# A change to a kernel

A Trainium2 kernel in raw Bass. Each change is traced through the code before it is run; then its result is given, and at the end why.

## The inputs

From the reference program:

~~~python
D_MODEL = 1024
BATCH = 1
SEQ = 256
DEPTH = 2
GLA_HEADS = 4
GLA_DK = 64
GLA_DV = 128
GLA_RANK = 16
GLA_TAU = 16.0
GLA_CHUNK = 64
DIFF_HEADS = 4
DIFF_DH = 64
DIFF_DV = 2 * DIFF_DH
Q_BLOCK = 128
REL_BUCKETS = 32
REL_MAX_DIST = 128
N_GROUPS = 4
EXPERTS_PER_GROUP = 8
N_EXPERTS = N_GROUPS * EXPERTS_PER_GROUP
TOP_K = 2
D_EXPERT = D_MODEL // 2
RMS_EPS = 1e-6
GLA_QK_W = GLA_HEADS * GLA_DK
GLA_V_W = GLA_HEADS * GLA_DV
DIFF_QK_W = DIFF_HEADS * 2 * DIFF_DH
DIFF_V_W = DIFF_HEADS * DIFF_DV
IN_SPLITS = (GLA_QK_W, GLA_QK_W, GLA_V_W, GLA_V_W, GLA_RANK, GLA_RANK,
             DIFF_QK_W, DIFF_QK_W, DIFF_V_W, D_MODEL, D_MODEL)
D_IN = GLA_QK_W * 2 + GLA_V_W * 2 + GLA_RANK * 2 + DIFF_QK_W * 2 + DIFF_V_W + D_MODEL * 2
GRID_W = 64
CTX_LEN = 256
HEAD_DIM = 128
A_HEADS = 4
A_KV_HEADS = 2
B_HEADS = 4
B_KV_HEADS = 2
Q_WIDTH = (A_HEADS + B_HEADS) * HEAD_DIM
KV_WIDTH = 2 * (A_KV_HEADS + B_KV_HEADS) * HEAD_DIM
BLOCK = 128
WINDOW = 128
ROPE_THETA = 10000.0
def setup_inputs(seed=0):
    out = dict(first_inputs(seed))
    for name, value in second_inputs(seed + 1).items():
        if name != "x":
            out[name + "_2"] = value
    return out
def setup_inputs(seed=0):
    import zlib
    import numpy as np
    out = dict(_drawn_inputs(seed))
    spreads = {}
    factors = {'b_ada': 2.966,
     'gla_b_up': 6.078,
     'gla_norm_g': 4.025,
     'diff_qnorm_g': 8.0,
     'diff_knorm_g': 8.0,
     'diff_lambda': 5.177,
     'diff_subnorm_g': 3.345,
     'b_router_group': 8.0,
     'b_router_expert': 7.818,
     'norm_g_2': 3.335,
     'q_norm_g_2': 8.0,
     'k_norm_g_2': 8.0,
     'sink_2': 8.0,
     'ffn_conv_b_2': 5.972}
    for name, (base, spread) in spreads.items():
        noise = np.random.default_rng([zlib.crc32(name.encode()), seed]).standard_normal(out[name].shape)
        drawn = base * np.exp(spread * noise) if base else spread * noise
        out[name] = __import__('jax').numpy.asarray(drawn.astype(out[name].dtype))
    for name, factor in factors.items():
        out[name] = (out[name] * factor).astype(out[name].dtype)
    return out
~~~

## The kernel

This version passes the check below. Parts that the changes do not touch are left out, as marked.

~~~python
import math
from contextlib import ExitStack
import numpy as np
import concourse.bass as bass
from concourse import mybir
F32 = mybir.dt.float32
I32 = mybir.dt.int32
F32R = mybir.dt.float32r
ALU = mybir.AluOpType
ACT = mybir.ActivationFunctionType
AXX = mybir.AxisListType.X
D = 1024
# ... lines 13 to 15 left out
NOV = 7
# ... lines 17 to 28 left out
CONST_COLS = {}
def constants():
# ... lines 31 to 54 left out
    pos = np.stack([tok // 64, tok % 64]).astype(np.float32)
# ... lines 56 to 58 left out
    out, at = [], 0
# ... lines 60 to 74 left out
        self.sem, self.by, self.n, self.at = sem, by, 0, {}
    def inc(self, *name):
        self.n += self.by
        if name:
            self.at[name] = self.n
        return self.sem, self.by
# ... lines 81 to 89 left out
        self.at[name] = self.n
# ... lines 91 to 93 left out
        self.bufs, self.where, self.ends, self.before = bufs, {}, {}, {}
# ... lines 95 to 97 left out
    def turn(self, *name, among=None):
        among = among or tuple(range(len(self.bufs)))
        n = self.n.get(among, 0)
        i = among[n % len(among)]
        self.n[among] = n + 1
        assert name not in self.held and (COUNTING[0] or name in self.ends), name
        self.before[name], self.held[i], self.where[name] = self.held[i], name, i
        return self.free(*name)
# ... lines 106 to 115 left out
    def until(self, name, steps, *step):
        self.ends[name] = steps, step
# ... lines 118 to 123 left out
class Lane:
    def __init__(self, op):
        self.op, self.seen = op, {}
    def wait_ge(self, sem, value):
        if sem is not None and value > self.seen.get(id(sem), 0):
            self.op.wait_ge(sem, value)
            self.seen[id(sem)] = value
    def part(self):
# ... lines 132 to 140 left out
    def wait_ge(self, sem, value):
        return self
# ... lines 143 to 150 left out
def v3(ap, n):
    return ap.rearrange("p (k t) -> p k t", k=n)
# ... lines 153 to 156 left out
def sl(k, n=256):
    return slice(k * n, (k + 1) * n)
def build(nc, A, out):
    CST_W = sum(w for _, w in CONST_COLS.values())
    with ExitStack() as ctx:
# ... lines 162 to 168 left out
        def in_turn(bufs):
            turns.append(Turns(bufs))
            return turns[-1]
# ... lines 172 to 176 left out
        cst = sb("cst", [128, CST_W])
        def C(name, a=0, b=None):
            at, w = CONST_COLS[name]
            return cst[:, at + a:at + (w if b is None else b)]
        ident = C("ident")
# ... lines 182 to 199 left out
        AR, ARr = both("AR", ARN)
        crep = sb("crep", [128, 512])[:, :]
        modrow = sb("modrow", [128, 512])[:, :]
        ps = [ctx.enter_context(nc.psum_tensor(f"ps{i}", [128, 512], F32)) for i in range(8)]
        acc = ps[4:8]
# ... lines 205 to 209 left out
        def small(n):
            a = sm_at[0]
            sm_at[0] += n
            assert sm_at[0] <= 512
            return smal[:, a:a + n]
        def area(at=0, top=ARN):
            here = [at]
            def take(n, rounded=False):
                a = here[0]
                here[0] += n
                assert here[0] <= top, here[0]
                return (AR[:, a:a + n], ARr[:, a:a + n]) if rounded else AR[:, a:a + n]
            return take
        q_cst0, q_cst, q_c, q_tab = steps("d_cst0", 16), steps("d_cst", 16), steps("d_c", 16), steps("d_tab", 16)
# ... lines 224 to 229 left out
        pe_pro, dve_pro, act_pro = steps("pe_pro"), steps("dve_pro"), steps("act_pro")
# ... lines 231 to 234 left out
        pe_moe, dve_moe, act_moe = steps("pe_moe"), steps("dve_moe"), steps("act_moe")
# ... lines 236 to 239 left out
        bank = in_turn(ps[0:4])
# ... lines 241 to 258 left out
        def unit_parts(name):
            _, of, k, w, sel, _ = units[place[name]]
# ... lines 261 to 270 left out
        def act_units(act, upto):
            while hi_at[0] < min(upto, len(units)):
                name, of, k, w, sel, _ = units[hi_at[0]]
# ... lines 274 to 278 left out
                act.op.activation(hi, raw, ACT.Copy).then_inc(*act_hi.inc(*name))
                his.until(name, pe_unit, *name)
        def low_part(lane, name, of, k, w, sel, count):
            hi, lo = unit_parts(name)
            lane.wait_ge(*act_hi[name])
            lane.op.tensor_tensor(lo, sel(chunk(of, k, w)), hi.bitcast(F32), ALU.subtract).then_inc(*count.inc(*name))
# ... lines 285 to 294 left out
                    low_part(pool, name, of, k, w, sel, pool_lo)
        def mm(pe, out_, lhsT, rhs, start, stop, **kw):
            return pe.op.matmul(out_, lhsT, rhs, start=start, stop=stop, **kw)
        def mm3(pe, out_, a, b, start, stop, **kw):
# ... lines 299 to 304 stand in the diff
                unit((*name, m), name, 8, 256, lambda v, m=m: v[:, :, m * 128:(m + 1) * 128], by)
        def sp_tm(sp, name, W, a0, by):
            load(sp, name, by_rows(W[:, a0:a0 + 256]), 8, 256)
            for m in range(2):
# ... lines 309 to 338 left out
        for src, names in ((A["b_ada"].rearrange("l (r p) -> (l r) p", p=128), [(f"ba{l}", 48) for l in range(2)]),
# ... lines 340 to 350 left out
            n, at = 0, nrow
# ... lines 352 to 354 left out
            while at < nrow:
                r, m = at % 128, min(nrow - at, 128 - at % 128)
                row_src.append((at // 128, r, m, src[n:n + m, :]))
                n, at = n + m, at + m
# ... lines 359 to 365 left out
        def sp_prologue(sp):
            for n, src in enumerate((A["c"][0, :], A["c_2"][0, :], A["c_ctx_2"])):
                sp.op.dma_start(crow[n * 8:(n + 1) * 8, :], r128(src)).then_inc(*q_c.inc("all"))
            load(sp, ("x",), A["x"][0].rearrange("(j p) d -> p j d", p=128), 2, 1024)
        def small_rows(eng, first):
            q = q_rows0 if first else q_rows
            for j, r, m, src in row_src:
                if (j == 0) != first:
                    continue
                if src.shape[1] == 64:
                    for h in range(2):
                        eng.op.dma_start(cols[r:r + m, j * 128 + 64 * h:j * 128 + 64 * h + 64], src).then_inc(*q.inc("all"))
                else:
                    eng.op.dma_start(cols[r:r + m, j * 128:(j + 1) * 128], src).then_inc(*q.inc("all"))
        def act_prologue(act):
            act.op.dma_start(cst[:, 0:512], A["cst"][:, 0:512]).then_inc(*q_cst0.inc("all"))
            small_rows(act, True)
            act.op.dma_start(relb[:, :], A["rel_bias"]).then_inc(*q_tab.inc("all"))
            act.op.dma_start(ohb, A["onehot"]).then_inc(*q_tab.inc("all"))
            act.wait_ge(*dve_pro["ccol"])
            act.op.activation(ctanh, ccol, ACT.Tanh, scale=0.5).then_inc(*act_pro.inc("ctanh"))
# ... lines 387 to 489 left out
        MODS = [(A["w_ada"][l], f"ba{l}", 0, l * 48) for l in range(2)]
# ... lines 491 to 541 left out
        def dve_mods_turn(dve):
            if mod_row["dve"]:
                n, r = mod_row["dve"]
                mod_row["dve"] = None
                _, bname, _, at = MODS[n]
# ... lines 547 to 572 left out
        def pe_means(pe, tag, mat, kn, n, sq):
            pe.wait_ge(*(q_cst0 if mat == "m1024" else q_cst)["all"])
# ... lines 575 to 585 left out
        class Rstd:
# ... lines 587 to 592 left out
            def pe_stats(self, pe):
                pe.wait_ge(*self.banks.turn("norm", self.tag))
                b = self.banks["norm", self.tag]
                for k in range(8):
                    pe.wait_ge(*act_norm[self.squared(k)])
                    for j in range(2):
                        a = k * 256 + j * 128
                        t = mm(pe, b[:, j:j + 1], self.sq[:, a:a + 128], C("m1024", 0, 1), k == 0 and j == 0, k == 7,
                               skip_group_check=True)
# ... lines 602 to 607 left out
            def dve_diagonal(self, dve):
# ... lines 609 to 611 left out
                for j in range(2):
                    dve.op.tensor_scalar(diag[:, j * 128:(j + 1) * 128], ident, self.st[:, j:j + 1], None,
                                         ALU.mult).then_inc(*dve_norm.inc(self.tag, "diagonal"))
            def pe_spread(self, pe):
                pe.wait_ge(*self.banks.turn("spread", self.tag))
                pe.wait_ge(*q_cst0["all"])
                pe.wait_ge(*dve_norm[self.tag, "diagonal"])
                mm(pe, self.rs, C("ones"), diag[:, :], True, True).then_inc(*pe_norm.inc(self.tag, "spread"))
                self.banks.until(("spread", self.tag), *self.until)
        class NormMod:
            def __init__(self, tag, src, ready, dst, g, scale, shift, mod, sq, split=False):
                self.tag, self.src, self.ready, self.dst, self.g = tag, src, ready, dst, g
                self.scale, self.shift, self.mod, self.sq, self.split = scale, shift, mod, sq, split
                self.coef = small(8)
# ... lines 626 to 633 left out
            def act_apply(self, act, between=lambda k: None):
                act.wait_ge(*dve_norm[self.tag, "coef"])
                for k in range(8):
                    between(k)
                    act.wait_ge(*dve_norm[self.tag, "scaled", k])
                    act.op.activation(self.full[:, sl(k)], self.full[:, sl(k)], ACT.Identity, scale=self.coef[:, k:k + 1],
                                      bias=self.shift[:, k:k + 1]).then_inc(*act_norm.inc(self.tag, "out", k))
                    if self.split and k:
                        self.act_high(act, k - 1)
                if self.split:
                    self.act_high(act, 7)
# ... lines 645 to 654 stand in the diff
                self.dve_apply(dve, gap)
            def dve_coef(self, dve):
                dve.wait_ge(*dve_mod[self.mod])
                dve.op.scalar_tensor_tensor(self.coef, self.scale, 1.0, self.g, ALU.add, ALU.mult).then_inc(*dve_norm.inc(self.tag, "coef"))
            def dve_apply(self, dve, gap=0):
                self.dve_scale(dve)
                dve_mods(dve, gap)
# ... lines 662 to 670 left out
            def dve_low(self, dve, k):
                dve.wait_ge(*act_norm[self.tag, "high", k])
                dve.op.tensor_tensor(XL[:, sl(k)], self.sq[:, sl(k)], XH[:, sl(k)].bitcast(F32),
                                     ALU.subtract).then_inc(*dve_norm.inc(self.tag, "low", k))
            def done(self, k):
                return dve_norm[self.tag, "low", k] if self.split else act_norm[self.tag, "out", k]
        def act_halves(act, tag, hi, src, ready, n=8):
            for k in range(n):
                act.wait_ge(*ready(k))
                act.op.activation(hi[:, sl(k)], src[:, sl(k)], ACT.Copy).then_inc(*act_norm.inc(tag, "high", k))
        def dve_halves(dve, tag, hi, lo, src, n=8):
            for k in range(n):
                dve.wait_ge(*act_norm[tag, "high", k])
                dve.op.tensor_tensor(lo[:, sl(k)], src[:, sl(k)], hi[:, sl(k)].bitcast(F32),
                                     ALU.subtract).then_inc(*dve_norm.inc(tag, "low", k))
# ... lines 686 to 946 left out
        def pe_gla_out(pe, l, m, u):
# ... lines 948 to 955 left out
            for half in range(2):
                c = 2 * j + half
                for d in range(2):
# ... lines 959 to 962 left out
                    t = mm(pe, bo[:, c * 64:(c + 1) * 64], m.st[d][f][r0:r0 + 64, n * 128:(n + 1) * 128],
                           m.qd[d][r0:r0 + 64, f * 256 + c * 64:f * 256 + (c + 1) * 64], False, half == 1,
                           skip_group_check=True)
# ... lines 966 to 1109 left out
        def dve_branch(dve, l, m, which, g):
            gate = m.ga[g if which == "a" else 4 + g]
# ... lines 1112 to 1378 left out
        def dve_half(dve, tag, hi, lo, src, k):
            dve.wait_ge(*act_norm[tag, "high", k])
            dve.op.tensor_tensor(lo[:, sl(k)], src[:, sl(k)], hi[:, sl(k)].bitcast(F32), ALU.subtract).then_inc(*dve_norm.inc(tag, "low", k))
        def stages(n, parts, gap):
            for u in range(n + len(parts) - 1):
                for i, part in enumerate(parts):
                    if 0 <= u - i < n:
                        if i == len(parts) - 1:
                            gap(u - i)
                        part(u - i)
        class Moe:
            pass
        def moe_bufs(l):
            m = Moe()
            m.xtok, m.sq = area(3072)(2048), area(9472)(2048)
            m.cs = small(16)
            m.coef, m.shift, m.wsh = small(8), mods[:, l * 48 + 24:l * 48 + 32], AR[:, 11520:11808]
            take = area(5120, ARN - 2048)
            m.rs, m.rsh = take(2), take(36)
            m.lg = take(72)
            m.goh, m.ex = take(8), take(8)
            m.gmx, m.gmi, m.m1x, m.m1i, m.m2x, m.m2i = (take(2) for _ in range(6))
            m.ngm, m.gs, m.pg, m.e2, m.g1, m.g2 = (take(2) for _ in range(6))
# ... lines 1402 to 1415 stand in the diff
        def row_pairs(w):
            return w.rearrange("(p k) f -> p (k f)", k=2).rearrange("p (o f) -> p o f", o=1)
        def by_twos(ap, k, at=0):
            a = at + k // 2 * 256 + k % 2
            return ap[:, a:a + 255:2]
        def sp_moe(sp, l):
# ... lines 1422 to 1439 left out
            with sp.op.If(flag > 0):
                part = sp.part()
                for j in range(NOV):
                    part.wait_ge(*dve_over[l]["ints"])
                    part.wait_ge(*(pe_over[l]["scatter", j - 1] if j else pe_moe["scatter", l, 15]))
                    e = part.op.value_load(ints[0:1, l * 16 + j:l * 16 + j + 1], min_val=0, max_val=31)
                    for n in range(6):
                        W, r = (W1, n) if n < 4 else (W2, n - 4)
                        src = W[bass.ds(e, 1), r * 256:(r + 1) * 256, :].rearrange("o (p k) f -> p (o k) f", p=128)
                        part.op.dma_start(v3(slot_at[2 + n][0], 2), src).then_inc(*q_over[l].inc("w", j, n))
                over_end(part, l)
        def over_end(part, l):
            part.wait_ge(*pe_over[l]["scatter", NOV - 1])
        def wr3(l):
            return wr[:, l * 288:(l + 1) * 288].rearrange("p (k f) -> p k f", k=8)
        def dve_router_weights(dve, l, m):
            w = wr3(l)
            dve.wait_ge(*q_sml["all"])
# ... lines 1458 to 1460 left out
            dve.op.tensor_tensor(v3(m.wsh, 8), w, m.shift[:, :, None].broadcast_to([128, 8, 36]), ALU.mult).then_inc(*dve_moe.inc("wsh", l))
            dve.wait_ge(*dve_moe.now())
            dve.op.tensor_tensor(w, w, m.coef[:, :, None].broadcast_to([128, 8, 36]), ALU.mult).then_inc(*dve_moe.inc("wr", l))
        def pe_router_shift(pe, l, m):
            pe.wait_ge(*bank.turn("shift", l))
            pe.wait_ge(*q_sml["all"])
# ... lines 1467 to 1478 left out
        def pe_tokens(pe, l, m, g):
            if g == 0:
                pe.wait_ge(*hbank.turn("router", l))
# ... lines 1482 to 1495 left out
        def pe_stats(pe, l, m, g):
            r = hbank["router", l]
            for k in (2 * g, 2 * g + 1):
                pe.wait_ge(*act_moe["sq", l, k])
                for j in range(2):
                    a = k * 256 + j * 128
                    t = mm(pe, r[:, 72 + j:73 + j], m.sq[:, a:a + 128], C("m1024", 0, 1), False, k == 7, skip_group_check=True)
            t.then_inc(*pe_moe.inc("stats", l, g))
        def act_tokens(act, l, m, g):
            for k in (2 * g, 2 * g + 1):
                act.wait_ge(*dve_mix["x", l, k])
                act.op.activation(m.sq[:, sl(k)], xT[:, sl(k)], ACT.Square).then_inc(*act_moe.inc("sq", l, k))
            if g == 3:
                act.wait_ge(*pe_moe["stats", l, 3])
                act.op.activation(m.rs, hbank["router", l][:, 72:74], ACT.Sqrt, bias=eps[:, 0:1]).then_inc(*act_moe.inc("root", l))
            act.wait_ge(*pe_moe["xtok", l, g])
            act.op.activation(m.xtok.rearrange("p (j k c) -> p k j c", j=2, k=8)[:, 2 * g:2 * g + 2],
                              bank["xtok", l, g][:, :].rearrange("p (k j c) -> p k j c", k=2, j=2),
                              ACT.Copy).then_inc(*act_moe.inc("xtok", l, g))
        def dve_router_shift(dve, l, m):
            dve.wait_ge(*pe_moe["shift", l])
            dve.op.tensor_copy(m.rsh, bank["shift", l][:, 0:36]).then_inc(*dve_moe.inc())
            dve.op.tensor_copy(m.cs.rearrange("p (i n odd) -> p i odd n", i=2, odd=2),
                               bank["shift", l][:, 64:80].rearrange("p (i odd n) -> p i odd n", i=2, odd=2)).then_inc(*dve_moe.inc("shift", l))
# ... lines 1520 to 1525 stand in the diff
            pe.wait_ge(*dve_moe["sel", l])
            b = bank["places", l]
            s3 = v3(m.sel, 2)
            mm(pe, b[:, 0:32], C("before"), s3[:, 0, :], True, True)
            mm(pe, b[:, 32:64], C("ones"), s3[:, 0, :], True, False)
            mm(pe, b[:, 32:64], C("before"), s3[:, 1, :], False, True).then_inc(*pe_moe.inc("places", l))
            bank.until(("places", l), dve_moe, "pos", l)
            pe.wait_ge(*bank.turn("count", l))
            b = bank["count", l]
            mm(pe, b[:, 0:32], C("ones"), s3[:, 0, :], True, False)
            mm(pe, b[:, 0:32], C("ones"), s3[:, 1, :], False, True).then_inc(*pe_moe.inc("count", l))
            bank.until(("count", l), dve_moe, "cnt", l)
        def act_router(act, l, m):
            act_tokens(act, l, m, 3)
            lg3 = v3(m.lg, 2)
            act.wait_ge(*dve_moe["ngm", l])
            for j in range(2):
                act.op.activation(m.ex[:, j * 4:j * 4 + 4], lg3[:, j, 0:4], ACT.Exp, bias=m.ngm[:, j:j + 1],
                                  accum_out=m.gs[:, j:j + 1]).then_inc(*act_moe.inc("gs", l, j))
            if l == 1:
                for k in range(0, 8, 2):
                    act.wait_ge(*pe_pro["ctx", k])
                    act.op.activation(hcT[:, k * 256:k * 256 + 512], bank["ctx", k][:, :], ACT.Copy).then_inc(*act_pro.inc("ctx", k))
            act.wait_ge(*dve_moe["e2", l])
            act.op.activation(m.e2, m.e2, ACT.Exp).then_inc(*act_moe.inc("e2", l))
        def dve_first_max(dve, src3, n, oh3, mx, mi):
# ... lines 1552 to 1557 left out
            dve.op.tensor_tensor(oh3, src3, over(mx), ALU.is_equal).then_inc(*dve_moe.inc())
            dve.wait_ge(*dve_moe.now())
            dve.op.scalar_tensor_tensor(oh3, oh3, -64.0, both_("iota"), ALU.mult, ALU.add).then_inc(*dve_moe.inc())
# ... lines 1561 to 1563 left out
            dve.op.tensor_tensor(oh3, both_("iotam"), over(mi), ALU.is_equal).then_inc(*dve_moe.inc())
            dve.wait_ge(*dve_moe.now())
        def dve_router(dve, l, m):
            lg3, g3, m3 = v3(m.lg, 2), v3(m.goh, 2), v3(m.ml, 2)
            b = hbank["router", l]
            dve.wait_ge(*act_moe["root", l])
# ... lines 1570 to 1577 left out
            dve.op.tensor_scalar(m.goh, m.goh, 1.0, BIG, ALU.subtract, ALU.mult).then_inc(*dve_moe.inc())
# ... lines 1579 to 1587 left out
            dve.op.tensor_tensor(m.e2, m.m2x, m.m1x, ALU.subtract).then_inc(*dve_moe.inc("e2", l))
            dve.wait_ge(*act_moe["gs", l, 1])
            dve.op.reciprocal(m.pg, m.gs).then_inc(*dve_moe.inc())
            dve.wait_ge(*act_moe["e2", l])
# ... lines 1592 to 1596 left out
            dve.op.scalar_tensor_tensor(m.pos, b[:, 0:64], 1024.0, m.sel, ALU.add, ALU.mult).then_inc(*dve_moe.inc())
            dve.wait_ge(*dve_moe.now())
            dve.op.tensor_scalar(m.pos, m.pos, 1024.0, None, ALU.subtract).then_inc(*dve_moe.inc("pos", l))
        def dve_gates(dve, l, m):
# ... lines 1601 to 1604 left out
            gt3 = v3(m.gate, 2)
            for j in range(2):
                dve.op.tensor_scalar(gt3[:, j, :], v3(m.o1, 2)[:, j, :], m.g1[:, j:j + 1], None, ALU.mult).then_inc(*dve_moe.inc())
            dve.wait_ge(*dve_moe.now())
            for j in range(2):
                dve.op.scalar_tensor_tensor(gt3[:, j, :], v3(m.o2, 2)[:, j, :], m.g2[:, j:j + 1], gt3[:, j, :], ALU.mult,
                                            ALU.add).then_inc(*dve_moe.inc("gate", l))
        def dve_blocks(dve, l, m):
# ... lines 1613 to 1620 left out
            dve.op.tensor_tensor_scan(m.cum, C("ones", 0, 32), m.nb, 0.0, ALU.mult, ALU.add).then_inc(*dve_moe.inc())
            dve.wait_ge(*dve_moe.now())
            dve.op.tensor_copy(ints[0:1, l * 16 + 15:l * 16 + 16], m.cum[0:1, 31:32]).then_inc(*dve_moe.inc("flag", l))
        def pe_gather(pe, l, m, p, between=lambda: None):
            P3, G3 = m.P["P", l, p]
            pe.wait_ge(*dve_moe["P", l, p])
            pe.wait_ge(*act_moe["xtok", l, 3])
            for k4 in range(2):
                if k4:
                    between()
                pe.wait_ge(*bank.turn("xg", l, p, k4))
                b = bank["xg", l, p, k4]
                for k in range(4):
                    for j in range(2):
                        t = mm(pe, b[:, k * 128:(k + 1) * 128], by_twos(m.xtok, 4 * k4 + k, j * 1024), P3[:, j, :], j == 0, j == 1)
                t.then_inc(*pe_moe.inc("xg", l, p, k4))
# ... lines 1637 to 1644 stand in the diff
        def act_gather(act, l, m, p):
            act.wait_ge(*m.x.turn("x", l, p))
            act.wait_ge(*dve_moe["shift", l])
            act.wait_ge(*pe_moe["xg", l, p, 0])
            for k in range(4):
                act.op.activation(m.x["x", l, p][:, k * 128:(k + 1) * 128], bank["xg", l, p, 0][:, k * 128:(k + 1) * 128], ACT.Identity,
# ... lines 1651 to 1662 stand in the diff
                    dve.op.tensor_scalar(P3[:, j, c], C("iota"), p3[:, j, at], m.rs[:, j:j + 1], ALU.is_equal,
                                         ALU.mult).then_inc(*dve_moe.inc("P", l, p))
            if p == 0:
                dve_gates(dve, l, m)
            dve.wait_ge(*dve_moe["gate", l])
# ... lines 1668 to 1675 stand in the diff
            dve.wait_ge(*m.x.free("x", l, p))
            dve.wait_ge(*dve_moe["shift", l])
            dve.wait_ge(*pe_moe["xg", l, p, 1])
            for k in range(4, 8):
                c = slice((k - 4) * 128, (k - 3) * 128)
                dve.op.tensor_scalar(m.x["x", l, p][:, k * 128:(k + 1) * 128], bank["xg", l, p, 1][:, c], m.cs[:, k:k + 1],
                                     m.cs[:, 8 + k:9 + k], ALU.mult, ALU.add).then_inc(*dve_moe.inc("xg", l, p))
        def pe_up(pe, l, m, p):
# ... lines 1684 to 1692 stand in the diff
                        pe.wait_ge(*landed(name))
                        t = mm(pe, bank["up", l, p, half][64 * e:64 * e + 64, :], x3[:, k, 64 * e:64 * e + 64],
                               chunk(name, 2, 1024)[:, k % 2, half * 512:(half + 1) * 512], k == 0, k == 7)
                        if k % 2 and half:
# ... lines 1697 to 1701 left out
        def act_up(act, l, m, p):
            act.wait_ge(*m.th.turn("th", l, p))
            act.wait_ge(*pe_moe["w1", l, 2 * p + 1, 3])
            act.op.activation(m.th["th", l, p], bank["up", l, p, 0][:, :], ACT.Tanh, scale=0.5).then_inc(*act_moe.inc("th", l, p))
        def dve_up(dve, l, m, p):
            t = m.th["th", l, p]
            dve.wait_ge(*act_moe["th", l, p])
# ... lines 1709 to 1711 left out
        def pe_turn(pe, l, m, p):
# ... lines 1713 to 1717 left out
            m.th.until(("th", l, p), pe_moe, "turn", l, p)
# ... lines 1719 to 1723 left out
        def pe_down(pe, l, m, p):
            h3 = v3(m.h["h", l, p], 4)
            for half in range(2):
                pe.wait_ge(*bank.turn("down", l, p, half))
            pe.wait_ge(*dve_moe["turn", l, p])
            for k in range(4):
                for half in range(2):
                    for e in range(2):
                        name = ("w2", l, 2 * p + e, k // 2)
                        pe.wait_ge(*landed(name))
                        t = mm(pe, bank["down", l, p, half][64 * e:64 * e + 64, :], h3[:, k, 64 * e:64 * e + 64],
                               chunk(name, 2, 1024)[:, k % 2, half * 512:(half + 1) * 512], k == 0, k == 3)
                        if k % 2 and half:
                            t.then_inc(*pe_moe.inc(*name))
# ... lines 1738 to 1752 stand in the diff
                hbank.until((name, n), *evac(n))
# ... lines 1754 to 1767 stand in the diff
        def pe_moe_all(pe, l, m):
            pe_gather(pe, l, m, 0)
            for p in range(NE // 2):
                pe_up(pe, l, m, p)
# ... lines 1772 to 1785 left out
            with pe.op.If(flag > 0):
                pe_over_all(pe.part(), l, m)
# ... lines 1788 to 1806 left out
        def dve_moe_all(dve, l, m):
# ... lines 1808 to 1821 left out
            with dve.op.If(flag > 0):
                dve_over_all(dve.part(), l, m)
            g2 = mods[:, l * 48 + 40:l * 48 + 48]
            dve.wait_ge(*pe_moe["scatter", l, NE // 2 - 1])
            for k in range(8):
# ... lines 1827 to 1833 stand in the diff
            ind3, gt3, prod3, p13 = v3(m.ind, NOV), v3(m.gate, 2), v3(m.prod, 2), v3(m.p1, 2)
            dve.wait_ge(*pe_moe["scatter", l, NE // 2 - 1])
            for j in range(NOV):
                dve.op.tensor_scalar(ind3[:, j, :], m.cum, float(j), None, ALU.is_le).then_inc(*D_.inc())
# ... lines 1838 to 1844 left out
            dve.op.tensor_tensor(m.off, m.cp, C("iota", 0, NOV), ALU.subtract).then_inc(*D_.inc())
# ... lines 1846 to 1848 left out
            dve.op.tensor_scalar(m.p1, m.pos, 1024.0, None, ALU.add).then_inc(*D_.inc())
            dve.wait_ge(*D_.now())
            dve.op.tensor_copy(ints[0:1, l * 16:l * 16 + NOV], m.ejc[0:1, :]).then_inc(*D_.inc("ints"))
            for j in range(NOV):
                two = slice(2 * j, 2 * j + 2)
                dve.op.tensor_scalar(m.oh, C("iota", 0, 32), m.ej[:, j:j + 1], None, ALU.is_equal).then_inc(*D_.inc())
# ... lines 1855 to 1860 left out
                dve.op.tensor_tensor(prod3, gt3, ohb_, ALU.mult).then_inc(*D_.inc())
# ... lines 1862 to 1865 left out
            for j in range(NOV):
                if j:
                    dve.wait_ge(*pe_over[l]["scatter", j - 1])
                for t_ in range(2):
                    at = slice(2 * j + t_, 2 * j + t_ + 1)
                    dve.op.tensor_scalar(P3[:, t_, 0:64], C("iota"), m.pj[:, at], m.rs[:, t_:t_ + 1], ALU.is_equal,
                                         ALU.mult).then_inc(*D_.inc())
                    dve.op.tensor_scalar(G3[:, t_, 0:64], C("iota"), m.pj[:, at], m.gj[:, at], ALU.is_equal,
                                         ALU.mult).then_inc(*D_.inc("P", j))
                dve.wait_ge(*pe_over[l]["GT", j])
                for k in range(8):
                    dve.op.tensor_scalar(xv[:, k * 64:(k + 1) * 64], ps[0][:, k * 64:(k + 1) * 64], m.cs[:, k:k + 1],
                                         m.cs[:, 8 + k:9 + k], ALU.mult, ALU.add).then_inc(*D_.inc("xg", j))
                dve.wait_ge(*act_over[l]["th", j])
# ... lines 1880 to 1883 left out
                dve.op.tensor_copy(hv[:, 0:256], ps[0][:, 0:256]).then_inc(*D_.inc("turn", j))
                dve.wait_ge(*pe_over[l]["down", j])
                dve.op.tensor_copy(yv[0:64, 512:1024], ps[3][0:64, :]).then_inc(*D_.inc("y", j))
            over_end(dve, l)
        def act_over_all(act, l, m):
            P3, G3, xv, gv, tv, hv, yv = over_bufs(m)
            for j in range(NOV):
                act.wait_ge(*pe_over[l]["GT", j])
                act.op.activation(gv[0:64, :], ps[1][0:64, 0:256], ACT.Copy).then_inc(*act_over[l].inc("GT", j))
                act.wait_ge(*pe_over[l]["up", j])
                act.op.activation(tv[0:64, :], ps[2][0:64, :], ACT.Tanh, scale=0.5).then_inc(*act_over[l].inc("th", j))
                act.wait_ge(*pe_over[l]["down", j])
                act.op.activation(yv[0:64, 0:512], ps[2][0:64, :], ACT.Copy).then_inc(*act_over[l].inc("y", j))
            over_end(act, l)
        def pe_over_all(pe, l, m):
            P3, G3, xv, gv, tv, hv, yv = over_bufs(m)
            x3, h3 = v3(xv[:, 0:512], 8), v3(hv[:, 0:256], 4)
            slot = [v3(slot_at[2 + n][0], 2) for n in range(6)]
            for j in range(NOV):
                pe.wait_ge(*dve_over[l]["P", j])
# ... lines 1904 to 1908 left out
                t.then_inc(*pe_over[l].inc("GT", j))
                pe.wait_ge(*dve_over[l]["xg", j])
# ... lines 1911 to 1926 left out
                for d in range(8):
                    t = mm(pe, acc[d // 2][:, sl(d % 2)], yv[0:64, d * 128:(d + 1) * 128], gv[0:64, :], False, False,
                           skip_group_check=True)
# ... lines 1930 to 2175 left out
        def dve_attend(dve, m):
            scale = 128.0 ** -0.5
            def logits(u):
# ... lines 2179 to 2192 left out
                else:
                    dve.op.tensor_reduce(st_[:, 0:1], b[:, :], AXX, ALU.max).then_inc(*dve_att.inc())
                    dve.wait_ge(*dve_att.now())
                    dve.op.tensor_scalar(st_[:, 0:1], st_[:, 0:1], -scale, None, ALU.mult).then_inc(*dve_att.inc("amax", u))
# ... lines 2197 to 2218 left out
        def pe_out(pe, l, hi):
            for c in range(2):
                for j in range(2):
                    pe.wait_ge(*bank.turn("out", l, c, j))
                for k in range(8):
# ... lines 2224 to 2228 left out
                    for j in range(2):
# ... lines 2230 to 2234 left out
                        if (c, k, j) == (1, 6, 0):
                            t.then_inc(*pe_ffn.inc("half", l))
# ... lines 2237 to 2252 left out
        class PostNorm:
            def __init__(self, tag, order, y, summed, banks, g, gate, mod):
                self.tag, self.order, self.y, self.summed, self.banks = tag, order, y, summed, banks
                self.g, self.gate, self.mod = g, gate, mod
                take = area(8724)
                self.tok, self.sq = take(2048), take(2048)
                self.parts, self.rs, self.coef = small(4), small(2), small(8)
# ... lines 2260 to 2263 left out
            def act(self, act, done=0):
# ... lines 2265 to 2268 left out
                act.op.activation(self.rs, self.rs, ACT.Sqrt, bias=eps[:, 0:1], scale=1.0 / 1024).then_inc(*act_norm.inc(self.tag, "root"))
                act.wait_ge(*dve_norm[self.tag, "rstd"])
                for j, c in ((0, 0), (0, 1), (1, 1)):
                    act.op.activation(self.half(j, c), self.y(j, c)[:, :], ACT.Copy, scale=self.rs[:, j:j + 1]).then_inc(*act_norm.inc(self.tag, "copied", j, c))
            def half(self, j, c):
                return self.tok[:, j * 1024 + c * 512:j * 1024 + (c + 1) * 512]
# ... lines 2275 to 2280 stand in the diff
                        pe.wait_ge(*count[tuple(step)])
                    pe.wait_ge(*self.banks.turn("back", self.tag, k))
                    for j in range(2):
                        t = pe.op.transpose(self.banks["back", self.tag, k][:, j * 128:(j + 1) * 128],
                                            self.tok[:, j * 1024 + k * 128:j * 1024 + (k + 1) * 128], ident)
                    t.then_inc(*pe_norm.inc(self.tag, "back", k))
                    self.banks.until(("back", self.tag, k), dve_norm, self.tag, "x", k)
            def dve(self, dve):
                dve.wait_ge(*dve_mod[self.mod])
                dve.op.tensor_tensor(self.coef, self.gate, self.g, ALU.mult).then_inc(*dve_norm.inc())
                dve.wait_ge(*act_norm[self.tag, "sq"])
                p2 = v3(self.parts, 2)
# ... lines 2293 to 2296 left out
                dve.op.tensor_scalar(self.half(1, 0), self.y(1, 0)[:, :], self.rs[:, 1:2], None, ALU.mult).then_inc(*dve_norm.inc(self.tag, "copied", 1, 0))
                for k in range(8):
                    dve.wait_ge(*pe_norm[self.tag, "back", k])
                    dve.op.scalar_tensor_tensor(xT[:, sl(k)], self.banks["back", self.tag, k][:, 0:256], self.coef[:, k:k + 1],
# ... lines 2301 to 2501 left out
        def sp_output(sp):
            for j in range(2):
                sp.wait_ge(*dve_ffn["final", j, 1])
                sp.op.dma_start(out[0, j * 128:(j + 1) * 128, :], ot[:, j * 1024:(j + 1) * 1024]).then_inc(*q_out.inc("all"))
            sp.wait_ge(*q_out["all"])
# ... lines 2507 to 2513 left out
        norm1, normA, normF = [], [], []
# ... lines 2515 to 2555 left out
            sp_output(sp)
        def pe_program(pe):
            pe_prologue(pe)
            norm1[0].pe(pe)
            pe_mods(pe, 8)
# ... lines 2561 to 2567 stand in the diff
            pe_heads(pe, att, normA[0])
# ... lines 2569 to 2581 stand in the diff
        def act_program(act):
            act_prologue(act)
            for l in range(2):
                norm1[l].act_stats(act)
                if l == 0:
                    act_table(act)
                if l == 0:
                    act.wait_ge(*q_scr["all"])
                    norm1[0].act_apply(act, lambda k: act_units(act, k // 2 - 1))
                else:
                    act_units(act, ahead(("qk", 1, 0, 0)))
                    norm1[1].act_apply(act)
# ... lines 2594 to 2596 left out
            act_heads(act, att, normA[0])
# ... lines 2598 to 2668 left out
        def _(eng):
            sp_program(Lane(eng))
        @block.tensor
        def _(eng):
            pe_program(Lane(eng))
        @block.scalar
        def _(eng):
            act_program(Lane(eng))
        @block.vector
        def _(eng):
            dve_program(Lane(eng))
        @block.gpsimd
        def _(eng):
# ... lines 2682 to 2706 left out
~~~

## The check

Each version is built for the chip and then run in the instruction-level simulator with its race detector on. The run must end, and the outputs must be finite and agree with the reference within bounds. A version can fail by a data race, a semaphore race, a deadlock, NaN or inf, wrong values, a read of memory that it has not written, or a refusal by the build. The simulator fills memory that was never written with NaN and refuses most reads of bytes that still belong to an earlier tile.

## Change 1, to the kernel above

~~~diff
--- before.py
+++ after.py
@@ -299,6 +299,13 @@
             mm(pe, out_, a[0], b[1], start, False, **kw)
             mm(pe, out_, a[1], b[0], False, False, **kw)
             return mm(pe, out_, a[0], b[0], False, stop, **kw)
+        def pe_busy(pe, banks, n, *name):
+            pe.wait_ge(*q_cst0["all"])
+            pe.wait_ge(*banks.turn("busy", *name))
+            for _ in range(n):
+                t = mm(pe, banks[("busy", *name)][:, :], C("ones"), cst[:, 0:512], True, True)
+            t.then_inc(*pe_pro.inc("busy", *name))
+            banks.until(("busy", *name), pe_pro, "busy", *name)
         def sp_fm(sp, name, W, a0, by):
             load(sp, name, by_rows(W[:, a0:a0 + 256]), 8, 256)
             for m in range(2):
@@ -645,10 +652,14 @@
             def act_high(self, act, k):
                 act.wait_ge(*act_norm[self.tag, "out", k])
                 act.op.activation(XH[:, sl(k)], self.sq[:, sl(k)], ACT.Copy).then_inc(*act_norm.inc(self.tag, "high", k))
-            def pe(self, pe, gap=0):
+            def pe(self, pe, gap=0, busy=0):
                 self.r.pe_stats(pe)
+                if busy:
+                    pe_busy(pe, bank, 1, self.tag, "diagonal")
                 self.r.pe_spread(pe)
                 pe_mods(pe, gap)
+                if busy > 1:
+                    pe_busy(pe, bank, busy, self.tag, "applied")
             def dve(self, dve, gap=0):
                 self.r.dve_diagonal(dve)
                 self.dve_coef(dve)
@@ -1402,14 +1413,15 @@
             m.ml, m.o1, m.o2 = take(64), take(64), take(64)
             m.gate, m.sel, m.pos = take(64), take(64), take(64)
             m.cnt, m.nb, m.cum = take(32), take(32), take(32)
-            Pb, Gb, GT = take(512), take(512), take(512)
+            Pb, Gb, (GT, GTr) = take(512), take(512), take(512, True)
             m.P = in_turn([(v3(Pb[:, n * 256:(n + 1) * 256], 2), v3(Gb[:, n * 256:(n + 1) * 256], 2)) for n in range(2)])
-            m.GT = in_turn([GT[:, n * 256:(n + 1) * 256] for n in range(2)])
-            xg, th, hb, ysb = take(2048), take(1024), take(1024), take(2048)
+            m.GT = in_turn([(GT[:, n * 256:(n + 1) * 256], GTr[:, n * 256:(n + 1) * 256]) for n in range(2)])
+            m.gp = in_turn([small(1) for _ in range(2)])
+            xg, th, hb, ysb = take(2048), take(1024), take(1024), take(2048, True)
             m.x = in_turn([xg[:, n * 1024:(n + 1) * 1024] for n in range(2)])
             m.th = in_turn([th[:, n * 512:(n + 1) * 512] for n in range(2)])
             m.h = in_turn([hb[:, n * 512:(n + 1) * 512] for n in range(2)])
-            m.y = in_turn([ysb[:, n * 1024:(n + 1) * 1024] for n in range(2)])
+            m.y = in_turn([ysb])
             m.ind, m.ej, m.cp, m.off = take(NOV * 32), take(NOV), take(NOV), take(NOV)
             m.pj, m.gj, m.prod, m.oh, m.ejc, m.p1 = take(2 * NOV), take(2 * NOV), take(64), take(32), take(NOV), take(64)
             return m
@@ -1520,6 +1532,7 @@
         def pe_router(pe, l, m):
             pe_tokens(pe, l, m, 3)
             pe_stats(pe, l, m, 3)
+            pe_busy(pe, bank, 5 - 2 * l, "router", l)
             if l == 1:
                 pe_turn_tokens(pe, ("ctx",), "ctx", act_pro)
             pe.wait_ge(*bank.turn("places", l))
@@ -1637,8 +1650,13 @@
                 bank.until(("xg", l, p, k4), (act_moe, dve_moe)[k4], "xg", l, p)
             pe.wait_ge(*bank.turn("GT", l, p))
             pe.wait_ge(*dve_moe["G", l, p])
+            b, gt3 = bank["GT", l, p], v3(m.gate, 2)
             for j in range(2):
-                t = pe.op.transpose(bank["GT", l, p][:, j * 128:(j + 1) * 128], G3[:, j, :], ident)
+                pe.op.transpose(b[:, j * 128:(j + 1) * 128], G3[:, j, :], ident)
+            for e in range(2):
+                c = slice(64 * e, 64 * e + 64)
+                for j in range(2):
+                    t = mm(pe, b[c, 256:257], G3[:, j, c], gt3[:, j, 2 * p + e:2 * p + e + 1], j == 0, j == 1)
             t.then_inc(*pe_moe.inc("GT", l, p))
             m.P.until(("P", l, p), pe_moe, "GT", l, p)
             bank.until(("GT", l, p), act_moe, "GT", l, p)
@@ -1651,12 +1669,14 @@
                                   scale=m.cs[:, k:k + 1], bias=m.cs[:, 8 + k:9 + k]).then_inc(*act_moe.inc("xg", l, p))
             act.wait_ge(*m.GT.turn("GT", l, p))
             act.wait_ge(*pe_moe["GT", l, p])
-            act.op.activation(m.GT["GT", l, p], bank["GT", l, p][:, 0:256], ACT.Copy).then_inc(*act_moe.inc("GT", l, p))
+            act.op.activation(m.GT["GT", l, p][1], bank["GT", l, p][:, 0:256], ACT.Copy).then_inc(*act_moe.inc())
+            act.wait_ge(*m.gp.turn("gp", l, p))
+            act.op.activation(m.gp["gp", l, p], bank["GT", l, p][:, 256:257], ACT.Copy).then_inc(*act_moe.inc("GT", l, p))
         def dve_places(dve, l, m, p):
             dve.wait_ge(*m.P.turn("P", l, p))
             P3, G3 = m.P["P", l, p]
             dve.wait_ge(*dve_moe["pos", l])
-            p3, gt3 = v3(m.pos, 2), v3(m.gate, 2)
+            p3 = v3(m.pos, 2)
             for j in range(2):
                 for e in range(2):
                     c, at = slice(64 * e, 64 * e + 64), slice(2 * p + e, 2 * p + e + 1)
@@ -1668,8 +1688,7 @@
             for j in range(2):
                 for e in range(2):
                     c, at = slice(64 * e, 64 * e + 64), slice(2 * p + e, 2 * p + e + 1)
-                    dve.op.tensor_scalar(G3[:, j, c], C("iota"), p3[:, j, at], gt3[:, j, at], ALU.is_equal,
-                                         ALU.mult).then_inc(*dve_moe.inc("G", l, p))
+                    dve.op.tensor_scalar(G3[:, j, c], C("iota"), p3[:, j, at], None, ALU.is_equal).then_inc(*dve_moe.inc("G", l, p))
             if p == 0:
                 dve_blocks(dve, l, m)
         def dve_gather(dve, l, m, p):
@@ -1684,9 +1703,8 @@
             x3 = v3(m.x["x", l, p], 8)
             for half in range(2):
                 pe.wait_ge(*bank.turn("up", l, p, half))
-            pe.wait_ge(*act_moe["xg", l, p])
-            pe.wait_ge(*dve_moe["xg", l, p])
             for k in range(8):
+                pe.wait_ge(*(act_moe if k < 4 else dve_moe)["xg", l, p])
                 for half in range(2):
                     for e in range(2):
                         name = ("w1", l, 2 * p + e, k // 2)
@@ -1738,15 +1756,23 @@
                             slots.until(name, pe_moe, *name)
             m.h.until(("h", l, p), pe_moe, "w2", l, 2 * p + 1, 1)
             for half in range(2):
-                bank.until(("down", l, p, half), (act_moe, dve_moe)[half], "y", l, p)
+                bank.until(("down", l, p, half), dve_moe, "y", l, p, half)
         def act_down(act, l, m, p):
             act.wait_ge(*m.y.turn("y", l, p))
             act.wait_ge(*pe_moe["w2", l, 2 * p + 1, 1])
-            act.op.activation(m.y["y", l, p][:, 0:512], bank["down", l, p, 0][:, :], ACT.Copy).then_inc(*act_moe.inc("y", l, p))
+            act.wait_ge(*act_moe["GT", l, p])
+            for half in range(2):
+                act.op.activation(m.y["y", l, p][1][:, sl(half, 512)], bank["down", l, p, half][:, :], ACT.Copy,
+                                  scale=m.gp["gp", l, p]).then_inc(*act_moe.inc("y", l, p, half))
         def dve_down(dve, l, m, p):
             dve.wait_ge(*m.y.free("y", l, p))
             dve.wait_ge(*pe_moe["w2", l, 2 * p + 1, 1])
-            dve.op.tensor_copy(m.y["y", l, p][:, 512:1024], bank["down", l, p, 1][:, :]).then_inc(*dve_moe.inc("y", l, p))
+            y, yr = m.y["y", l, p]
+            for half in range(2):
+                dve.wait_ge(*act_moe["y", l, p, half])
+                dve.op.scalar_tensor_tensor(yr[:, sl(2 + half, 512)], bank["down", l, p, half][:, :], m.gp["gp", l, p],
+                                            y[:, sl(half, 512)], ALU.mult, ALU.subtract).then_inc(*dve_moe.inc("y", l, p, half))
+            m.gp.until(("gp", l, p), dve_moe, "y", l, p, 1)
         def take_acc(pe, name, evac):
             for n in range(3):
                 pe.wait_ge(*hbank.turn(name, n))
@@ -1754,14 +1780,14 @@
             pe.wait_ge(*mbank.turn(name))
             mbank.until((name,), *evac(3))
         def pe_scatter(pe, l, m, p):
-            pe.wait_ge(*act_moe["y", l, p])
-            pe.wait_ge(*dve_moe["y", l, p])
-            pe.wait_ge(*act_moe["GT", l, p])
+            pe.wait_ge(*act_moe["y", l, p, 1])
+            pe.wait_ge(*dve_moe["y", l, p, 1])
             if p == 0:
                 take_acc(pe, ("moe", l), lambda n: (dve_moe, "x", l, 7))
             for d in range(8):
-                t = mm(pe, acc[d // 2][:, sl(d % 2)], m.y["y", l, p][:, d * 128:(d + 1) * 128], m.GT["GT", l, p],
-                       p == 0 and d % 2 == 0, False, skip_group_check=True)
+                for part in range(2):
+                    t = mm(pe, acc[d // 2][:, sl(d % 2)], m.y["y", l, p][1][:, sl(8 * part + d, 128)], m.GT["GT", l, p][1],
+                           p == 0 and d % 2 == 0 and part == 0, False, skip_group_check=True)
             t.then_inc(*pe_moe.inc("scatter", l, p))
             m.y.until(("y", l, p), pe_moe, "scatter", l, p)
             m.GT.until(("GT", l, p), pe_moe, "scatter", l, p)
@@ -1827,7 +1853,7 @@
                 dve.op.scalar_tensor_tensor(xT[:, sl(k)], acc[k // 2][:, sl(k % 2)], g2[:, k:k + 1], xT[:, sl(k)], ALU.mult,
                                             ALU.add).then_inc(*dve_moe.inc("x", l, k))
         def over_bufs(m):
-            return (*m.P.bufs[0], m.x.bufs[0], m.GT.bufs[0], m.th.bufs[0], m.h.bufs[0], m.y.bufs[0])
+            return (*m.P.bufs[0], m.x.bufs[0], m.GT.bufs[0][0], m.th.bufs[0], m.h.bufs[0], m.y.bufs[0][0][:, 0:1024])
         def dve_over_all(dve, l, m):
             P3, G3, xv, gv, tv, hv, yv = over_bufs(m)
             D_ = dve_over[l]
@@ -2275,6 +2301,7 @@
             def copied(self, j, c):
                 return (dve_norm if (j, c) == (1, 0) else act_norm), self.tag, "copied", j, c
             def pe(self, pe):
+                pe_busy(pe, self.banks, 3, self.tag)
                 for k in range(8):
                     for j in range(2):
                         count, *step = self.copied(j, k // 4)
@@ -2561,7 +2588,7 @@
             pe_mods_turn(pe)
             for l in range(2):
                 if l == 1:
-                    norm1[l].pe(pe, 3)
+                    norm1[l].pe(pe, 3, 1)
                 pe_mixer(pe, l, mix[l], norm1[l])
                 pe_router(pe, l, moe[l])
                 pe_moe_all(pe, l, moe[l])
@@ -2569,13 +2596,13 @@
             pe_attend(pe, att)
             for l in range(2):
                 if l == 1:
-                    normA[1].pe(pe)
+                    normA[1].pe(pe, 0, 2)
                     pe_fourier(pe, normA[1])
                 pe_out(pe, l, (att.hi, fhi)[l])
                 if l == 0:
                     pe_mods_turn(pe)
                 postA[l].pe(pe)
-                normF[l].pe(pe)
+                normF[l].pe(pe, 0, 2)
                 pe_ffn_all(pe, l, ffn)
                 postF[l].pe(pe)
             pe_output(pe, postF[1])
~~~

### Trace

1. Hunks in order.
- `pe_busy`: new; n matmuls `C("ones")` × `cst[:, 0:512]` into a bank taken in turn; semaphore `pe_pro`.
- `NormMod.pe`: calls `pe_busy` on `bank` when `busy` is set.
- `moe_bufs`: `GT` and `ysb` taken with `AR` and `ARr` views; `m.y` one 2048-column buffer; new `m.gp`, two `small(1)`.
- `pe_router`: `pe_busy`, n = 5 or 3.
- `pe_gather`: four one-column matmuls into `b[c, 256:257]`.
- `act_gather`: GT copied to the `ARr` view; gate column copied to `m.gp`.
- `dve_places`: `G3` becomes a plain one-hot.
- `pe_up`: the `xg` waits move into the k loop.
- `pe_down`, `act_down`, `dve_down`: ScalarE writes the high part, VectorE the low part; both banks freed by `dve_moe["y", l, p, half]`.
- `pe_scatter`: 16 matmuls on `ARr` views; its wait on `act_moe["GT", l, p]` removed.
- `over_bufs`: plain views of GT and y.
- `PostNorm.pe` and `pe_program`: `pe_busy` calls.

2. `pe_busy`. Is its input written? It waits `q_cst0["all"]`, the DMA of `cst[:, 0:512]`, as `pe_spread` does before using `C("ones")`. The output is [128, 512] fp32, one bank. It waits for the previous holder through `banks.turn` and frees the bank with its own `pe_pro` increment on the last matmul. Could `start=True` break an open group? Only its own bank is cleared; the router sums live in `hbank["router", l]`. Each call shifts the rotation by one. The previous holder's release in each case, and which pool `PostNorm.banks` is, are in left-out lines. In `pe_router` the last four `bank` turns include `("xtok", l, g)`, freed by ScalarE work that depends on `pe_moe["stats", l, 3]` and `pe_moe["xtok", ...]`, both issued before the call, so no cycle shows there.

3. Space. `take(n, True)` advances by the same n: 512 for GT, 2048 for y. The arena total is unchanged. `small` grows by 2 per layer, 4 in all, against `assert sm_at[0] <= 512`; the running total cannot be formed from the printed lines.

4. Gate column. For slot s of expert 2p+e the result is the sum over tokens of `G3[t, j, s] * gate[t, j, 2p+e]`, over j = 0, 1. `G3[:, j, c]` is [128, 64], the rhs [128, 1], the output partitions 0–63 or 64–127. Is `m.gate` ordered? `dve_places` waits `dve_moe["gate", l]` before writing G3, and `pe_gather` waits `dve_moe["G", l, p]`. Does `j == 0` spoil the transposes in columns 0:256? The Trainium skill, "PSUM — Partial Sum Buffer", states that a first matmul clears the written-bits of the bank on the quadrants written, not the data. The transposed data stays readable; e = 0 and e = 1 use different quadrants; j = 1 adds onto j = 0. Matmuls complete in program order, so the increment on the last `t` covers the transposes. Unselected tokens have `pos` = −1024 and match no `iota` value, so empty slots get gate 0.

5. `act_gather` tail. The bank is freed by `act_moe["GT", l, p]`, now on the second copy. The first copy increments the same counter one earlier, so the named value counts both. `m.gp` turn p waits `dve_moe["y", l, p-2, 1]`; that follows ScalarE's `y` step of p−2, two trips back. `act_down` reads `m.gp` as `scale` after `act.wait_ge(*act_moe["GT", l, p])`, which closes the same-engine read. `dve_down` reads it after `act_moe["y", l, p, half]`, a later count.

6. `pe_up`. k = 0..3 read `x3[:, k]`, written by `act_gather` for k in `range(4)`, and wait on `act_moe["xg"]`, whose name holds the last of four increments. k = 4..7 are written by `dve_gather` and wait on `dve_moe["xg"]`. Each read has its wait.

7. Down banks. Can ScalarE and VectorE read one bank together? VectorE reads half 0 after `act_moe["y", l, p, 0]` while ScalarE reads half 1, another of the four banks; half 1 only after ScalarE's second increment. The release by VectorE implies ScalarE finished. `scalar_tensor_tensor` has one PSUM tensor, one SBUF tensor, one SBUF pointer scalar, all from partition 0.

8. Single `m.y`. ScalarE writes 0:1024, VectorE `sl(2, 512)` and `sl(3, 512)` = 1024:2048. Both wait for scatter p−1 through `turn` and `free`. Scatter reads `sl(8*part + d, 128)`: d = 0 gives 0:128 and 1024:1152; d = 7 gives 896:1024 and 1920:2048, all written. Does the tighter wait make a cycle? ScalarE's y for p needs scatter p−1. With four banks, a cycle would come if TensorE wanted the banks of down p, or anything queued behind y p on ScalarE or VectorE, before issuing scatter p−1; scatter p itself already needs y p, and the order of the three loops is in left-out lines. The one certain requirement is that scatter p−1 needs, of the y steps, only y p−1, which precedes y p on both engines.

9. Scatter arithmetic. High part hi = gate × down written through `ARr`; low = gate × down − hi, with hi read through the `AR` view, the same idiom as `hi.bitcast(F32)` in `low_part`. GT holds 0 or 1, exact under rounding. Both matmul operands come from `ARr` and were written through it, by ScalarE and VectorE. The start flag is set once per `acc` bank: p = 0, d even, part 0. It clears the bank's bits; part 1 adds on columns 0:256; odd d, part 0 finds bits clear and overwrites; part 1 adds. The removed GT wait: `act_moe["y", l, p, 1]` follows `act_down`'s wait on `act_moe["GT", l, p]`, so GT is covered.

10. Two views of one arena. The definition behind `both("AR", ARN)` is left out. Do bytes written as `ARr` get read as `AR`? In `dve_down`, yes, ordered by the `act_moe["y"]` wait. In the overflow branch `gv` and `yv` are `AR` views written before they are read: `gv[0:64, :]` by `act_over_all`, `yv` 0:512 and 512:1024 by ScalarE and VectorE, after `pe_moe["scatter", l, NE // 2 - 1]` through the `dve_over` chain. That branch builds its own gated `G3` from `m.gj`, unchanged. Whether the build or the simulator objects to mixed views of these bytes, the Trainium skill does not say.

11. Weighing. No printed line gives a certain fault. Possible ones, in the order met: a build refusal over `small` space or the rounded-view operands; a deadlock from shifted bank turns or the single y buffer; none is shown by printed lines. The riskiest new access is VectorE reading `bank["down", l, p, half]` and `y` beside ScalarE, closed by `dve.wait_ge(*act_moe["y", l, p, half])`. The version is expected to pass.

Verdict before the run: it passes the check (chance of passing: 66 in 100).

### Result

The version read memory that it had not written, or went out of bounds.

~~~text
RuntimeError: Attempt to read data for sbuf tensor AR (id: 29) accessed memory that's potentially conflicting with
  - ARr (line 163, 
~~~

## Trying a fix

The message reports a read through tensor `AR` (id 29) that touches memory conflicting with `ARr`; line 163 stands beside `ARr`, and the rest is cut, so the line of the read is not named. `act_down` writes the high part of `ysb` through `m.y["y", l, p][1]`, the `ARr` view. `dve_down` waits for `act_moe["y", l, p, half]`, then reads those bytes as `y[:, sl(half, 512)]`, the `AR` view. Step 10 saw this pair but left it open, and step 9 wrongly equated it with `hi.bitcast(F32)`, which keeps the writer's tensor. The semaphore orders the read but does not change its tensor. The repair must read through `ARr` with dtype F32. GT is written and read through `[1]`; the overflow's `gv` and `yv` are rewritten through `AR` first, so they need no change.

~~~diff
--- before.py
+++ after.py
@@ -1768,9 +1768,9 @@
             dve.wait_ge(*m.y.free("y", l, p))
             dve.wait_ge(*pe_moe["w2", l, 2 * p + 1, 1])
-            y, yr = m.y["y", l, p]
+            yr = m.y["y", l, p][1]
             for half in range(2):
                 dve.wait_ge(*act_moe["y", l, p, half])
                 dve.op.scalar_tensor_tensor(yr[:, sl(2 + half, 512)], bank["down", l, p, half][:, :], m.gp["gp", l, p],
-                                            y[:, sl(half, 512)], ALU.mult, ALU.subtract).then_inc(*dve_moe.inc("y", l, p, half))
+                                            yr[:, sl(half, 512)].bitcast(F32), ALU.mult, ALU.subtract).then_inc(*dve_moe.inc("y", l, p, half))
             m.gp.until(("gp", l, p), dve_moe, "y", l, p, 1)
         def take_acc(pe, name, evac):
~~~

Both halves now read the high part through the tensor that wrote it, at the same columns and as fp32, as `low_part` and `dve_low` do in the passing version. Waits, counts and space stay the same. The run reached execution, so the build's refusals are mostly behind it. What remains is a fault hidden behind this one: the overflow branch's mixed views, the gate column in PSUM, or a late deadlock in the bank turns. These weigh less than the match with the known idiom. Chance of passing: 85 in 100.

The patched version passed the check.

The run confirms that reading the high part through `ARr` clears the refusal and that the version passes; the patched version was not run on a chip. The patch keeps the same bytes, waits and arithmetic, so it only quiets the check while the program does the same as before. It gives up no overlap and no part of the change. The printed lines show no other place to mend, and the pass does not show that the overflow branch executed.

## Why change 1 failed

The rule comes from the message and the check's description: in the simulator most reads must go under the tensor that last wrote the bytes, and a semaphore wait does not change that ownership. Before the change `m.y` held plain `AR` slices, so ScalarE and VectorE wrote the buffer, and TensorE read it, under one name. The read was already ordered after ScalarE's write, so likely only the checker objects; the definition of `both` is left out, and no run on the chip is shown.

The trace in hindsight. Step 10 stood on the fault: "Do bytes written as `ARr` get read as `AR`? In `dve_down`, yes, ordered by the `act_moe["y"]` wait." It answered a question of ownership with an ordering and left the simulator's view open, although the check states that the simulator refuses most reads of bytes that still belong to an earlier tile.

Step 9's "the same idiom as `hi.bitcast(F32)` in `low_part`" was false. The printed `low_part`, `dve_low`, `dve_halves` and `dve_half` all retype the operand that ScalarE wrote; none switches to a second name. That difference was visible before the run.

Step 11 named this read as riskiest but tested it only for a race. It listed a build refusal over `small` space or the rounded-view operands, and a deadlock, instead; the patched version keeps the space, the rounded operands of the matmuls and the bank turns, and none of these faults occurred. Its "No printed line gives a certain fault" missed the unpacking `y, yr = m.y["y", l, p]`, which shows the second name, and its conclusion that the version would pass was wrong. The overflow views `gv` and `yv` remain plain `AR` views, written before they are read; whether that branch executed is not shown.

To carry over. When a change gives a buffer two names over the same bytes, such as `AR` and `ARr`, check for every read that the last write used the same name; here a value written through the rounded view is read back with `.bitcast(F32)` on that view, and a semaphore wait does not stand in for this.
